# A change to a kernel

A Trainium2 kernel in Tile. Each change is traced through the code before it is run; then its result is given, and at the end why.

## The inputs

From the reference program:

~~~python
D_MODEL = 2048
BATCH = 1
SEQ = 1024
DEPTH = 1
GRID_W = 64
CTX_LEN = 256
N_MIXERS = 2
N_HEADS = 16
HEAD_DIM = D_MODEL // N_HEADS
NA_MAX_ROWS = 8
NA_COLS = 16
CONV_WIDTH = 3
N_EXPERTS = 16
EC_FACTOR = 2
D_FF_EXPERT = D_MODEL // 2
N_MOD = 6
RMS_EPS = 1e-6
NEG_INF = -1e30
N_CONV_LAYERS = (DEPTH + N_MIXERS - 1) // N_MIXERS
N_NA_LAYERS = DEPTH // N_MIXERS
kernel_name = "hybrid_shortconv_natten_ecmoe_dit"
_drawn_inputs = setup_inputs
def setup_inputs(seed: int = 0) -> dict:
    key = jax.random.key(seed)
    ks = jax.random.split(key, 20)
    D, F, E = D_MODEL, D_FF_EXPERT, N_EXPERTS
    nrm = jax.random.normal
    return {
        'x': nrm(ks[0], (BATCH, SEQ, D), jnp.float32),
        'c': nrm(ks[1], (BATCH, D), jnp.float32),
        'ctx': nrm(ks[2], (BATCH, CTX_LEN, D), jnp.float32),
        'c_ctx': nrm(ks[3], (D,), jnp.float32),
        'w_ada': nrm(ks[4], (DEPTH, D, N_MOD * D), jnp.float32) * (0.5 * D ** -0.5),
        'b_ada': nrm(ks[5], (DEPTH, N_MOD * D), jnp.float32) * 0.01,
        'norm_g': 1.0 + 0.02 * nrm(ks[6], (DEPTH, 2, D), jnp.float32),
        'conv_w_in': nrm(ks[7], (N_CONV_LAYERS, D, 3 * D), jnp.float32) * D ** -0.5,
        'conv_w': nrm(ks[8], (N_CONV_LAYERS, CONV_WIDTH, D), jnp.float32) * CONV_WIDTH ** -0.5,
        'conv_w_out': nrm(ks[9], (N_CONV_LAYERS, D, D), jnp.float32) * D ** -0.5,
        'attn_w_qkv': nrm(ks[10], (N_NA_LAYERS, D, 3 * D), jnp.float32) * D ** -0.5,
        'attn_w_out': nrm(ks[11], (N_NA_LAYERS, D, D), jnp.float32) * D ** -0.5,
        'attn_rpb': 0.1 * nrm(ks[12], (N_NA_LAYERS, N_HEADS, 2 * NA_MAX_ROWS - 1, 2 * NA_COLS - 1), jnp.float32),
        'w_router': nrm(ks[13], (DEPTH, D, E), jnp.float32) * D ** -0.5,
        'w1': nrm(ks[14], (DEPTH, E, D, F), jnp.float32) * D ** -0.5,
        'w3': nrm(ks[15], (DEPTH, E, D, F), jnp.float32) * D ** -0.5,
        'w2': nrm(ks[16], (DEPTH, E, F, D), jnp.float32) * F ** -0.5,
        'final_g': 1.0 + 0.02 * nrm(ks[17], (D,), jnp.float32),
    }
def setup_inputs(seed=0):
    import zlib
    import numpy as np
    out = dict(_drawn_inputs(seed))
    spreads = {}
    factors = {'b_ada': 3.645, 'norm_g': 3.933, 'final_g': 2.823}
    for name, (base, spread) in spreads.items():
        noise = np.random.default_rng([zlib.crc32(name.encode()), seed]).standard_normal(out[name].shape)
        drawn = base * np.exp(spread * noise) if base else spread * noise
        out[name] = __import__('jax').numpy.asarray(drawn.astype(out[name].dtype))
    for name, factor in factors.items():
        out[name] = (out[name] * factor).astype(out[name].dtype)
    return out
~~~

## The kernel

This version passes the check below. Parts that the changes do not touch are left out, as marked.

~~~python
from contextlib import ExitStack
import concourse.bass as bass
import concourse.tile as tile
from concourse import mybir
from concourse._compat import with_exitstack
F32 = mybir.dt.float32
F32R = mybir.dt.float32r
BF16 = mybir.dt.bfloat16
I32 = mybir.dt.int32
AF = mybir.ActivationFunctionType
OP = mybir.AluOpType
AX = mybir.AxisListType
P = 128
N = 1024
D = 2048
E = 16
F = 1024
CAP = 128
NC_ = N // P
# ... lines 20 to 27 stand in the diff
def hybrid_layer(ctx: ExitStack, tc: tile.TileContext, x, c, w_ada, b_ada, norm_g, w_in, w_conv, w_out,
                 w_router, w1, w3, w2, final_g, out):
    nc = tc.nc
# ... lines 31 to 46 stand in the diff
        return psum.tile([P, 512], F32, name="tr", tag="tr", bufs=2)
    mm = nc.tensor.matmul
    def v3(t, b=128):
        return t.rearrange("p (a b) -> p a b", b=b)
    def split(raw, hi=None, lo=None):
        hi = part("hi") if hi is None else hi
        lo = part("lo") if lo is None else lo
        nc.scalar.copy(hi, raw)
        nc.vector.tensor_sub(lo, raw, hi.bitcast(F32))
        return hi, lo
# ... lines 57 to 62 left out
    before = consts.tile([P, P], BF16, name="before")
    nc.vector.tensor_scalar(before, iot, 0.0, None, op0=OP.is_gt)
    ones_b = consts.tile([P, P], BF16, name="ones_b")
    nc.vector.memset(ones_b, 1.0)
    ones = consts.tile([P, 1], F32, name="ones")
    nc.vector.memset(ones, 1.0)
    ones_row = consts.tile([1, P], F32, name="ones_row")
    nc.vector.memset(ones_row, 1.0)
    mhalf = consts.tile([P, 1], F32, name="mhalf")
    nc.vector.memset(mhalf, -0.5)
    slot_ids = iot
# ... lines 74 to 80 stand in the diff
    nc.scalar.dma_start(rows[96:128], dram(b_ada, 0, [P, 32], [1, P]))
    wr = consts.tile([P, KD, E], F32, name="wr")
    nc.scalar.dma_start(wr, dram(w_router, 0, [E, P], [P * E, KD], [1, E]))
    cols = consts.tile([P, P], F32, name="cols")
    silu_c = consts.tile([P, KD], F32, name="silu_c")
    ng1, ng2 = cols[:, 16:32], cols[:, 32:48]
    ba1 = cols[:, 96:112]
# ... lines 88 to 94 stand in the diff
        ps = tr_bank()
        nc.tensor.transpose(ps[:, :P], rows, ident)
        nc.vector.tensor_copy(cols, ps[:, :P])
        nc.scalar.activation(silu_c, cols[:, 0:16], AF.Silu)
        nc.vector.tensor_scalar(cols[:, 112:128], cols[:, 112:128], 1.0, None, op0=OP.add)
        ps = tr_bank()
        nc.tensor.transpose(ps[:, :16], rows2, ident[:16, :16])
        nc.vector.tensor_copy(fgc, ps[:, :16])
    g2c = consts.tile([P, KD], F32, name="g2c")
    def spread(dst, col, b):
        ps = tr_bank()
        for i in range(4):
            nc.tensor.transpose(ps[:, i * P:(i + 1) * P], col[:, 4 * b + i:4 * b + i + 1].to_broadcast([P, P]), ident)
        nc.scalar.copy(dst, ps)
    G1 = consts.tile([P, KD], F32, name="G1")
# ... lines 110 to 209 stand in the diff
        nc.vector.tensor_scalar(v, v, 1.0 / D, EPS, op0=OP.mult, op1=OP.add)
        rsqrt(ss[:, c_, 3:4], v)
    def x_scale(c_):
# ... lines 213 to 229 stand in the diff
    columns()
    x_scale(0)
    for c_ in range(NC_):
        if c_ + 2 < NC_:
            x_stats(c_ + 2)
# ... lines 235 to 352 stand in the diff
    wo_n = [0, 0]
    def wo_load():
        i = wo_n[0]
# ... lines 356 to 362 stand in the diff
    def wo_split():
        i = wo_n[1]
        if i >= len(wo_seq):
            return
        wo[wo_seq[i]] = split(wraw.pop(i))
# ... lines 368 to 370 left out
    def z_load(pt, i):
        c0, n = PARTS[pt]
        t = slot(name="zraw")[:, :zk(pt) * n * P]
        nc.sync.dma_start(v3(t, n * P), zd[i * zk(pt):(i + 1) * zk(pt), :, c0 * P:(c0 + n) * P]
                          .rearrange("k p t -> p k t"))
        zraw[pt, i] = t
    def z_split(pt, i):
        raw = zraw.pop((pt, i))
        w = zk(pt) * PARTS[pt][1] * P
        if pt == 0 and i == 0:
            hi, lo = own("xg", F32R, "hi"), own("xg", F32R, "lo")
        else:
            hi, lo = slot(F32R, "hi"), slot(F32R, "lo")
        zhl[pt, i] = split(raw, hi[:, :w], lo[:, :w])
    def x_load(pt, q):
        c0, n = PARTS[pt]
        xq_t[pt, q] = []
        for i in range(0, n, 2):
            m = min(2, n - i)
            t = slot(name="xq")[:, :m * 512]
            nc.sync.dma_start(v3(t, 512), dram(x, (c0 + i) * P * D + q * 512, [D, P], [P * D, m], [1, 512]))
            xq_t[pt, q].append(t)
    pre = []
    for kp in range(7):
        pre.append((lambda kp=kp: z_load(0, kp)))
        if kp:
            pre.append((lambda kp=kp: z_split(0, kp - 1)))
        if kp in (1, 2, 3, 4):
            pre.append(wo_load)
        if kp in (4, 5):
# ... lines 401 to 439 stand in the diff
    rbias_row = consts.tile([1, E], F32, name="rbias_row")
    ps = tr_bank()
    for k in range(KD):
        mm(ps[:1, :E], S2[:, k:k + 1], wr[:, k], start=k == 0, stop=k == KD - 1)
    nc.vector.tensor_copy(rbias_row, ps[:1, :E])
    def spread_bias():
        ps = tr_bank()
        mm(ps[:, :E], ones_row, rbias_row, start=True, stop=True)
        nc.vector.tensor_copy(rbias, ps[:, :E])
    g1b = [own("y", name="g1b") for _ in range(2)]
    for i in range(2):
        nc.gpsimd.dma_start(g1b[i], mods[:, i * 1024:(i + 1) * 1024].to_broadcast([P, 1024]))
    x1d = [scratch.tile([N, 1024], F32, name=f"x1d{i}") for i in range(2)]
    accd = [scratch.tile([N, 1024], F32, name=f"accd{i}") for i in range(2)]
    def out_mm(bank, pt, i, q, k):
        kz, n = zk(pt), PARTS[pt][1]
        zh, zl = zhl[pt, k // kz]
        wh, wl = wo[pt, q, k // 2]
        zs = slice((k % kz) * n * P + i * P, (k % kz) * n * P + (i + 1) * P)
        ws = slice((k % 2) * 512, (k % 2 + 1) * 512)
        mm(bank, zh[:, zs], wh[:, ws], start=k == 0, stop=False)
        mm(bank, zh[:, zs], wl[:, ws], start=False, stop=False)
        mm(bank, zl[:, zs], wh[:, ws], start=False, stop=k == KD - 1)
    ss2 = consts.tile([P, NC_, 4], F32, name="ss2")
    r2 = consts.tile([P, NC_], F32, name="r2")
    aff = consts.tile([P, NC_, E], F32, name="aff")
# ... lines 466 to 468 left out
    def part_of(ch):
        pt = 0 if ch < 3 else 1 if ch < 6 else 2
        return pt, ch - PARTS[pt][0]
    def xblock(ch, q):
# ... lines 473 to 484 stand in the diff
        for dst in (x1d, accd):
            for i in range(0, n, 2):
                m = min(2, n - i)
                r0 = (c0 + i) * P
                nc.gpsimd.dma_start(dst[q // 2][r0:r0 + m * P, (q % 2) * 512:(q % 2 + 1) * 512]
                                    .rearrange("(c p) d -> p c d", p=P),
                                    v3(xq_t[pt, q][i // 2], 512))
    def out_transpose(ch, q):
        xq = xblock(ch, q)
# ... lines 494 to 500 stand in the diff
        pt, i0 = part_of(ch)
        if pt not in lbank:
            lbank[pt] = acc_bank()
        for i in range(4):
            k = 4 * q + i
            mm(lbank[pt][:, i0 * E:(i0 + 1) * E], xT[:, i * P:(i + 1) * P], wrp[:, k],
               start=i0 == 0 and k == 0, stop=k == KD - 1, skip_group_check=True)
    log_todo = []
    def router_step():
        if log_todo:
            out_logits(*log_todo.pop(0))
        if todo:
            t = todo.pop(0)
# ... lines 514 to 557 left out
        while key not in wo:
# ... lines 559 to 562 left out
    def out_part(pt, hooks):
        c0, n = PARTS[pt]
        kz = zk(pt)
        for q in range(4):
# ... lines 567 to 570 left out
            bk = [acc_bank() for _ in range(n)]
# ... lines 572 to 621 left out
    def down_chunks(e):
        for hf in range(2):
            for k in range(KF):
                chunks.append((w2, e * F * D + k * P * D + hf * 1024, D, False))
# ... lines 626 to 632 left out
    down_chunks(E - 1)
    def is_nat(i):
        return chunks[i][3]
# ... lines 636 to 647 stand in the diff
    def c_split():
        i = nsplit[0]
        if i >= len(chunks):
            return
        if not is_nat(i):
            chl[i] = split(craw.pop(i))
        nsplit[0] += 1
    rows_e, rank_ps, rank_n = {}, {}, {}
    def rank_rows(e, c0, c1):
        if c0 == 0:
            rows_e[e] = slot(name="arow")
        for b in range(c0 // 4, (c1 + 3) // 4):
            lo, hi = max(c0, 4 * b), min(c1, 4 * b + 4)
            ps = tr_bank()
            for ch in range(lo, hi):
                nc.tensor.transpose(ps[:, (ch - 4 * b) * P:(ch - 4 * b + 1) * P],
                                    aff[:, ch, e:e + 1].to_broadcast([P, P]), ident)
            nc.scalar.copy(rows_e[e][:, lo * P:hi * P], ps[:, (lo - 4 * b) * P:(hi - 4 * b) * P])
    def rank_part(e, src, t0, t1):
        if e not in rank_ps:
            rank_ps[e] = acc_bank()
# ... lines 669 to 675 stand in the diff
        if t1 > m:
            nc.vector.tensor_scalar(g[:, m * P:t1 * P], row[:, m * P:t1 * P], a, None, op0=OP.is_le)
        own = t0 <= src < t1
        if own:
            nc.vector.scalar_tensor_tensor(g[:, N:N + P], row[:, src * P:(src + 1) * P], a, before,
                                           op0=OP.is_equal, op1=OP.mult)
        todo_mm = [(t, g[:, t * P:(t + 1) * P]) for t in range(t0, t1)]
        if own:
            todo_mm.append((src, g[:, N:N + P]))
        def count():
            for t, w in todo_mm:
                mm(ps[:, t:t + 1], w, ones_b[:, :1], start=rank_n[e] == 0, stop=True, skip_group_check=True)
                rank_n[e] += 1
        rank_todo.append(count)
    rank_todo = []
# ... lines 691 to 704 stand in the diff
    for i, f in enumerate(top_rounds(0)):
        hooks.setdefault((1 + i // 8, 2 * (i % 8)), []).append(f)
    out_part(1, hooks)
    hooks = {(0, 1): [lambda: rms2(1)], (0, 12): [lambda: softmax(1)], (1, 0): [lambda: rank_rows(0, 0, 6)]}
    for c_ in range(6):
        hooks.setdefault((1, 2 * c_ + 2), []).append(lambda c_=c_: rank_part(0, c_, 0, 6))
        hooks.setdefault((1, 2 * c_ + 4), []).insert(0, rank_flush)
    for i, f in enumerate(top_rounds(1)):
        hooks.setdefault((2 + i // 9, 1 + i % 9), []).append(f)
    for q in range(4):
        for k in range(1, 16, 2):
            hooks.setdefault((q, k), []).append(lambda q=q, k=k: prefetch(1 if k % 4 == 3 else q // 3,
                                                                         K1 + max(0, 2 * (4 * q + k // 4 - 12))))
    aux = consts.tile([P, NC_, E, 6], F32R, name="aux")
# ... lines 719 to 740 left out
        ps = tr_bank()
# ... lines 742 to 746 left out
    def place_2():
        pt = tr_bank()
# ... lines 749 to 753 left out
        for m in range(2):
            mm(pf4[:, m], before, ge[:, m], start=True, stop=False)
            for t in range(1, NC_):
                mm(pf4[:, m, t:], ones_b, ge[:, m, :NC_ - t], start=False, stop=t == NC_ - 1)
        nb = need[:, None, :].to_broadcast([P, NC_, E])
# ... lines 759 to 763 left out
        nc.vector.scalar_tensor_tensor(pos_all, pos_all, 1.0, sel, op0=OP.add, op1=OP.mult)
        nc.vector.tensor_scalar(pos_all, pos_all, -1.0, None, op0=OP.add)
    info, xg, oh_t = {}, {}, {}
    def select(e):
        if e == 0:
# ... lines 769 to 775 stand in the diff
            nc.vector.tensor_tensor(v3(oh)[:, 4 * b:4 * b + 4], slot_ids[:, None, :].to_broadcast([P, 4, P]),
                                    pos[:, 4 * b:4 * b + 4, None].to_broadcast([P, 4, P]), op=OP.is_equal)
            for k in range(4 * b, 4 * b + 4):
                mm(ps[:, :6], oh[:, k * P:(k + 1) * P], aux[:, k, e], start=k == 0, stop=k == NC_ - 1)
        inf = mp.tile([P, 4], F32, name="inf", bufs=4)
        idx = mp.tile([P, 1], I32, name="idx", bufs=4)
# ... lines 782 to 785 left out
    def half_rows(name):
        return own(name)
    def gather(e):
        idx = info[e][1]
        xg[e] = [half_rows("xg") for _ in range(2)]
        for hf in range(2):
# ... lines 792 to 800 left out
    def xe_part(e, b, quick=False):
# ... lines 802 to 805 left out
        t, hi, lo = xe[e][b // 2]
        g = xg[e][b // 2]
        ps = tr_bank()
# ... lines 809 to 824 left out
        for i in range(4):
            k = 4 * b + i
            s = slice((k % 8) * P, (k % 8 + 1) * P)
            nc.scalar.activation(t[:, s], ps[:, i * P:(i + 1) * P], AF.Identity, bias=S2[:, k:k + 1],
                                 scale=G2[:, k:k + 1])
        s = slice((b % 2) * 512, (b % 2 + 1) * 512)
        split(t[:, s], hi[:, s], lo[:, s])
    def use_chunk(i, banks, sf, sh, sl, first, last):
        if is_nat(i):
            w = craw.pop(i)
            for b in range(2):
                mm(banks[b], sf, w[:, b * 512:(b + 1) * 512], start=first, stop=last)
            return
        wh, wl = chl.pop(i)
        for w, a, f, l in ((wh, sh, first, False), (wl, sh, False, False), (wh, sl, False, last)):
            for b in range(2):
# ... lines 841 to 847 stand in the diff
            nc.vector.tensor_mul(hm[:, s], ub[b], hm[:, s])
        hmid[e] = hm
    def hid_part(e, b):
        if b == 0:
            hT2[e] = (slot(F32R, "hh"), slot(F32R, "hl"))
        hh, hl = hT2[e]
        hm = hmid[e]
        ps = tr_bank()
        for i in range(4):
            nc.tensor.transpose(ps[:, i * P:(i + 1) * P], hm[:, (4 * b + i) * P:(4 * b + i + 1) * P], ident)
        s = slice(b * 512, (b + 1) * 512)
        nc.scalar.copy(hh[:, s], ps)
# ... lines 860 to 866 stand in the diff
        while nsplit[0] <= min(i + SL, len(chunks) - 1):
            c_split()
        for _ in range(2):
            if nload[0] - i < kcap(i):
                c_load()
        return i
    def seg_up(e, hooks):
        ab = [acc_bank() for _ in range(2)]
        ub = [acc_bank() for _ in range(2)]
        for k in range(KD):
            t, xh, xl = xe[e][k // 8]
            s = slice((k % 8) * P, (k % 8 + 1) * P)
            for bk in (ab, ub):
# ... lines 880 to 884 left out
    def seg_down(e, hooks, emit):
        hh, hl = hT2[e]
        for hf in range(2):
# ... lines 888 to 895 left out
    def y_evac(e, hf, yb):
        y = half_rows("y")
        for b in range(2):
            s = slice(b * 512, (b + 1) * 512)
            nc.vector.scalar_tensor_tensor(y[:, s], yb[b], info[e][0][:, 2:3], g2b[hf][:, s], op0=OP.mult, op1=OP.mult)
        return y
    def down_scatter(e, hooks):
        def emit(hf, yb):
            y = y_evac(e, hf, yb)
            nc.gpsimd.indirect_dma_start(out=accd[hf][:, :],
                                         out_offset=bass.IndirectOffsetOnAxis(ap=info[e][1][:, :1], axis=0),
                                         in_=y, in_offset=None, compute_op=OP.add)
        seg_down(e, hooks, emit)
    rank_rows(0, 6, 8)
    for c_ in (6, 7, 0, 1, 2, 3, 4, 5):
        rank_part(0, c_, 0 if c_ > 5 else 6, 8)
# ... lines 912 to 918 stand in the diff
        c_split()
# ... lines 920 to 926 stand in the diff
        h = {k: [] for k in range(KD)}
        if e < E:
            h[8].append(lambda: select(e))
# ... lines 930 to 933 left out
    h = {k: [] for k in range(KD)}
# ... lines 935 to 937 left out
    for i, f in enumerate(rounds):
# ... lines 939 to 941 left out
    h[11] += [lambda: select(1), lambda: gather(1)]
    h[15] += [lambda: gathered(1, 0), lambda: gathered(1, 1)]
    seg_up(0, h)
# ... lines 945 to 951 stand in the diff
    for e in range(E - 2):
        h = {k: [] for k in range(16)}
        h[3].append(lambda: gathered(e + 2, 0))
# ... lines 955 to 959 left out
    L = E - 1
    oht = slot(F32R, "oht")
    h = {k: [] for k in range(16)}
    h[3].append(lambda: hid_part(L, 0))
    h[4].append(lambda: hid_part(L, 1))
    def oht_part(b):
        ps = tr_bank()
# ... lines 967 to 977 left out
        for hf in range(2):
# ... lines 979 to 989 left out
    def combine_0(ch):
        bk = [acc_bank() for _ in range(2)]
# ... lines 992 to 996 left out
        sq = slot(name="sq")
        nc.scalar.activation(sq, t, AF.Square, accum_out=sf[:, ch, 0:1])
    def combine_1(ch):
        bk = [acc_bank() for _ in range(2)]
# ... lines 1001 to 1003 left out
        sq = slot(name="sq")
# ... lines 1005 to 1012 left out
    def finish_0(ch):
        r, bk = sf[:, ch, 4:5], mid.pop(ch)
# ... lines 1015 to 1069 left out
        args.append(nc.dram_tensor(name, a.shape, mybir.dt.from_np(a.dtype), kind="ExternalInput").ap())
# ... lines 1071 to 1075 left out
~~~

## The check

Each version is built for the chip and then run in the instruction-level simulator with its race detector on. The run must end, and the outputs must be finite and agree with the reference within bounds. A version can fail by a data race, a semaphore race, a deadlock, NaN or inf, wrong values, a read of memory that it has not written, or a refusal by the build. The simulator fills memory that was never written with NaN and refuses most reads of bytes that still belong to an earlier tile. Tile gives a tile its slot at its first write; tiles of one tag take their slots in the order in which the code first writes them, while other ready work may be reordered; a deadlock over slots is found when the kernel is built.

## Change 1, to the kernel above

~~~diff
--- before.py
+++ after.py
@@ -20,8 +20,8 @@
 KD = D // P
 KF = F // P
 EPS = 1e-6
-NSLOT = 32
-NPART = 10
+TAGS = {"s": 28, "p": 9, "w": 4, "c": 4, "a": 3}
+NQ = 4
 def dram(t, offset, *dims):
     return bass.AP(tensor=t.tensor, offset=t.offset + offset, ap=[list(d) for d in dims])
 @with_exitstack
@@ -31,16 +31,16 @@
     x = x.rearrange("b n d -> (b n) d")
     out = out.rearrange("b n d -> (b n) d")
     consts = ctx.enter_context(tc.tile_pool(name="consts", bufs=1))
-    slots = ctx.enter_context(tc.tile_pool(name="slots", bufs=NSLOT))
+    slots = ctx.enter_context(tc.tile_pool(name="slots", bufs=4))
     scratch = ctx.enter_context(tc.tile_pool(name="scratch", bufs=1, space=bass.MemoryType.DRAM))
     psum = ctx.enter_context(tc.tile_pool(name="psum", bufs=2, space=bass.MemoryType.PSUM))
     ctx.enter_context(tc.manual_schedule())
-    def slot(dtype=F32, name="s"):
-        return slots.tile([P, 1024], dtype, name=name, tag="s")
+    def slot(dtype=F32, name="s", tag="s"):
+        return slots.tile([P, 1024], dtype, name=name, tag=tag, bufs=TAGS[tag])
     def own(tag, dtype=F32, name=None):
-        return slots.tile([P, 1024], dtype, name=name or tag, tag=tag, bufs=2)
+        return slot(dtype, name or tag, {"y": "c", "xg": "w"}[tag])
     def part(name):
-        return slots.tile([P, 1024], F32R, name=name, tag="p", bufs=NPART)
+        return slot(F32R, name, "p")
     def acc_bank():
         return psum.tile([P, 512], F32, name="acc", tag="acc", bufs=6)
     def tr_bank():
@@ -74,7 +74,7 @@
     nc.gpsimd.iota(slot_ids, pattern=[[1, P]], base=0, channel_multiplier=0, allow_small_or_imprecise_dtypes=True)
     work = ctx.enter_context(ExitStack())
     wp = work.enter_context(tc.tile_pool(name="work", bufs=2))
-    rows = slot(name="rows")[:, :P]
+    rows = slot(name="rows", tag="w")[:, :P]
     nc.scalar.dma_start(rows[0:16], dram(c, 0, [P, 16], [1, P]))
     nc.scalar.dma_start(rows[16:48], dram(norm_g, 0, [P, 32], [1, P]))
     nc.scalar.dma_start(rows[48:96], dram(w_conv, 0, [P, 48], [1, P]))
@@ -88,7 +88,7 @@
     ba2 = cols[:, 112:128]
     def wc(i, j):
         return cols[:, 48 + 16 * i + j:49 + 16 * i + j]
-    rows2 = slot(name="rows2")[:16, :P]
+    rows2 = slot(name="rows2", tag="w")[:16, :P]
     nc.scalar.dma_start(rows2, dram(final_g, 0, [P, 16], [1, P]))
     fgc = consts.tile([P, KD], F32, name="fgc")
     def columns():
@@ -110,100 +110,101 @@
     S1 = consts.tile([P, KD], F32, name="S1")
     G2 = consts.tile([P, KD], F32, name="G2")
     S2 = consts.tile([P, KD], F32, name="S2")
-    ada1_acc, ada1_ps, ada1_raw, ada1_n = {}, {}, {}, [0]
-    def load_ada1(upto):
-        while ada1_n[0] < min(upto, 64):
-            i = ada1_n[0]
-            g, r = divmod(i, 8)
-            t = slot(name="wa")
+    wa_raw = {}
+    def wa_load(i, tag):
+        g, r = divmod(i, 8)
+        t = slot(name="wa", tag=tag)
+        if g < 8:
             for a in range(2):
                 nc.sync.dma_start(t[:, a * 512:(a + 1) * 512].rearrange("p (m b) -> p m b", m=2),
                                   dram(w_ada, (2 * r + a) * P * 6 * D + g * 256, [6 * D, P], [D, 2], [1, 256]))
-            ada1_raw[i] = t
-            ada1_n[0] += 1
-    def load_win(h):
-        n, half = divmod(h, 2)
-        j, part = divmod(n, 3)
-        col = (2, 1, 0)[part] * D + j * P
-        t = slot(name="wraw")
-        nc.sync.dma_start(v3(t), dram(w_in, half * 8 * P * 3 * D + col, [3 * D, P], [P * 3 * D, 8], [1, P]))
-        return t
-    xrow = []
-    for c_ in range(NC_):
-        xrow.append([slots.tile([P, 1024], F32, name="xrow", tag="p", bufs=NPART) if c_ < 5 else slot(name="xrow")
-                     for _ in range(2)])
-        for hf in range(2):
-            nc.sync.dma_start(xrow[c_][hf], x[c_ * P:(c_ + 1) * P, hf * 1024:(hf + 1) * 1024])
-    load_ada1(8)
-    raws, whl = {}, {}
-    hhi, hlo = [None] * KD, [None] * KD
-    def win_split(h):
-        whl[h] = split(raws.pop(h))
-    def conv_in_mm(banks, h, k8, first, last):
-        whi, wlo = whl[h]
-        k = (h % 2) * 8 + k8
-        ws, wl = whi[:, k8 * P:(k8 + 1) * P], wlo[:, k8 * P:(k8 + 1) * P]
-        for i, (w, hh) in enumerate(((ws, hhi[k]), (ws, hlo[k]), (wl, hhi[k]))):
-            for b in range(2):
-                mm(banks[b], w, hh[:, b * 512:(b + 1) * 512], start=first and i == 0, stop=last and i == 2)
-    banks = {}
-    def conv_k(k, n):
-        if n not in banks:
-            banks[n] = [acc_bank(), acc_bank()]
-        conv_in_mm(banks[n], 2 * n + k // 8, k % 8, k == 0, k == KD - 1)
-        if k % 8 == 7:
-            whl.pop(2 * n + k // 8)
-    def ada1_step(i):
+        else:
+            m, q = divmod(g, 4)
+            col = m * D + q * 512
+            if r == 0:
+                a = wp.tile([P, 512], F32, name="ada_acc") if g < 20 else slot(name="ada_acc", tag="w")[:, :512]
+                nc.gpsimd.memset(a, 0.0)
+                nc.gpsimd.dma_start(a[0:1], dram(b_ada, col, [512, 1], [1, 512]))
+                wa_acc[g] = a
+            nc.sync.dma_start(v3(t, 512), dram(w_ada, r * 2 * P * 6 * D + col, [6 * D, P], [P * 6 * D, 2], [1, 512]))
+        wa_raw[i] = t
+    wa_acc, wa_ps = {}, {}
+    def wa_step(i, on_pe=()):
         g, r = divmod(i, 8)
-        if r == 0:
-            ada1_acc[g] = wp.tile([P, 512], F32, name="ada_acc")
-            ada1_ps[g] = tr_bank()
-        acc, ps = ada1_acc[g], ada1_ps[g]
-        t = ada1_raw.pop(i).rearrange("p (a m) -> p a m", a=2)
-        on_pe = r in ADA_PE
-        for a in range(2 - on_pe):
+        if r == 0 and g < 8:
+            wa_acc[g] = wp.tile([P, 512], F32, name="ada_acc")
+            if on_pe:
+                wa_ps[g] = tr_bank()
+        acc = wa_acc[g]
+        t = v3(wa_raw.pop(i), 512)
+        for a in range(2):
             k = 2 * r + a
-            if k == 0:
+            if k in on_pe:
+                for b in range(4):
+                    mm(wa_ps[g][:, b:b + 1], t[:, a, b * P:(b + 1) * P], silu_c[:, k:k + 1],
+                       start=k == on_pe[0] and b == 0, stop=False, skip_group_check=True)
+            elif k == 0 and g < 8:
                 nc.vector.tensor_scalar(acc, t[:, a], silu_c[:, k:k + 1], None, op0=OP.mult)
             else:
                 nc.vector.scalar_tensor_tensor(acc, t[:, a], silu_c[:, k:k + 1], acc, op0=OP.mult, op1=OP.add)
-        if on_pe:
-            k = 2 * r + 1
-            for b in range(4):
-                mm(ps[:, b:b + 1], t[:, 1, b * P:(b + 1) * P], silu_c[:, k:k + 1],
-                   start=r == ADA_PE[0] and b == 0, stop=False, skip_group_check=True)
-        load_ada1(i + 1 + LA1)
-    ADA_PE = (1, 3, 5, 7)
-    LA1 = 9
-    def ada1_sum(g):
-        acc, ps = ada1_acc.pop(g), ada1_ps[g]
+    mods = scratch.tile([1, D], F32, name="mods")
+    def wa_sum(g):
+        acc = wa_acc.pop(g)
+        m, q = divmod(g, 4)
+        if m == 2:
+            ps = tr_bank()
+            mm(ps[0:1], ones, acc, start=True, stop=True)
+            row = acc[0:1]
+            nc.scalar.copy(row, ps[0:1])
+            nc.gpsimd.dma_start(mods[:, q * 512:(q + 1) * 512], row)
+            return
+        first = g not in wa_ps
+        ps = wa_ps.pop(g, None)
+        if first:
+            ps = tr_bank()
         for b in range(4):
-            mm(ps[:, b:b + 1], acc[:, b * P:(b + 1) * P], ones, start=False, stop=True, skip_group_check=True)
-    def ada1_finish(g):
-        ps = ada1_ps.pop(g)
-        d2 = slice(2 * g, 2 * g + 2)
-        nc.vector.tensor_add(S1[:, d2], ps[:, 0:2], ba1[:, d2])
-        nc.vector.tensor_add(G1[:, d2], ps[:, 2:4], ba2[:, d2])
-        nc.vector.tensor_mul(G1[:, d2], G1[:, d2], ng1[:, d2])
-    hT_todo = {}
-    def hT(j):
-        th = slot(name="hT")
-        if j < 2:
-            hi, lo = part("hi"), part("lo")
-        elif j < 4:
-            hi, lo = own("y", F32R, "hi"), own("xg", F32R, "lo")
+            mm(ps[:, b:b + 1], acc[:, b * P:(b + 1) * P], ones, start=first and b == 0, stop=True,
+               skip_group_check=True)
+        if g < 8:
+            d2 = slice(2 * g, 2 * g + 2)
+            nc.vector.tensor_add(S1[:, d2], ps[:, 0:2], ba1[:, d2])
+            nc.vector.tensor_add(G1[:, d2], ps[:, 2:4], ba2[:, d2])
+            nc.vector.tensor_mul(G1[:, d2], G1[:, d2], ng1[:, d2])
+            return
+        s = slice(4 * q, 4 * q + 4)
+        if m == 4:
+            nc.vector.scalar_tensor_tensor(G2[:, s], ps[:, :4], 1.0, ng2[:, s], op0=OP.add, op1=OP.mult)
         else:
-            hi, lo = slot(F32R, "hi"), slot(F32R, "lo")
-        nc.scalar.activation(hi, xT[j], AF.Identity, bias=S1[:, j:j + 1], scale=G1[:, j:j + 1])
-        nc.scalar.activation(th, xT[j], AF.Identity, bias=S1[:, j:j + 1], scale=G1[:, j:j + 1])
-        hhi[j], hlo[j] = hi, lo
-        eng = nc.gpsimd if j % 2 and j < KD - 2 else nc.vector
-        hT_todo[j] = lambda: eng.tensor_tensor(lo, th, hi.bitcast(F32), op=OP.subtract)
+            nc.vector.tensor_copy((S2 if m == 3 else g2c)[:, s], ps[:, :4])
+    wa_n = [32, 32]
+    def wa_ahead(n, upto):
+        while wa_n[0] < min(wa_n[1] + n, upto):
+            wa_load(wa_n[0], "a" if wa_n[0] < 160 else "s")
+            wa_n[0] += 1
+    def wa_next(upto, ahead):
+        i = wa_n[1]
+        if i >= upto:
+            return
+        wa_ahead(1, upto)
+        wa_step(i)
+        wa_n[1] += 1
+        if i % 8 == 7:
+            wa_sum(i // 8)
+        wa_ahead(ahead, upto)
+    xrow = []
+    for c_ in range(NC_):
+        xrow.append([slot(name="xrow") for _ in range(2)])
+        for hf in range(2):
+            nc.sync.dma_start(xrow[c_][hf], x[c_ * P:(c_ + 1) * P, hf * 1024:(hf + 1) * 1024])
+    LA1 = 8
+    for i in range(LA1):
+        wa_load(i, "s")
     ss = consts.tile([P, NC_, 4], F32, name="ss")
-    xT = [slot(name="xT") for _ in range(KD)]
+    xT = {}
+    xs = scratch.tile([8, P, N], F32, name="xs")
     def x_stats(c_):
         for hf in range(2):
-            sq = slot(name="sq")
+            sq = slot(name="sq", tag="w")
             nc.scalar.activation(sq, xrow[c_][hf], AF.Square, accum_out=ss[:, c_, hf:hf + 1])
         v = ss[:, c_, 2:3]
         nc.vector.tensor_add(v, ss[:, c_, 0:1], ss[:, c_, 1:2])
@@ -213,17 +214,21 @@
         for hf in range(2):
             nc.vector.tensor_scalar(xrow[c_][hf], xrow[c_][hf], ss[:, c_, 3:4], None, op0=OP.mult)
     def x_transpose(c_):
-        s = slice(c_ * P, (c_ + 1) * P)
         for q in range(4):
             ps = acc_bank()
             for i in range(4):
                 k = (4 * q + i) % 8
                 nc.tensor.transpose(ps[:, i * P:(i + 1) * P], xrow[c_][q // 2][:, k * P:(k + 1) * P], ident)
-            for i in range(4):
-                if q < 2 - c_ % 2:
-                    nc.scalar.copy(xT[4 * q + i][:, s], ps[:, i * P:(i + 1) * P])
-                else:
-                    nc.vector.tensor_copy(xT[4 * q + i][:, s], ps[:, i * P:(i + 1) * P])
+            if c_ % 2 == 0:
+                xT[q, c_ // 2] = slot(name="xT", tag="c" if q == 0 else "p" if q > 1 or c_ == 6 else "a")
+            t = v3(xT[q, c_ // 2], 256)[:, :, (c_ % 2) * P:(c_ % 2 + 1) * P]
+            if q == 1 or (q == 3 and c_ % 2):
+                nc.scalar.copy(t, v3(ps))
+            else:
+                nc.vector.tensor_copy(t, v3(ps))
+            if c_ % 2 and q > 1:
+                nc.gpsimd.dma_start(xs[4 * q - 8:4 * q - 4, :, (c_ - 1) * P:(c_ + 1) * P].rearrange("k p t -> p k t"),
+                                    v3(xT.pop((q, c_ // 2)), 256))
         xrow[c_] = None
     x_stats(0)
     x_stats(1)
@@ -235,118 +240,271 @@
         if c_ + 1 < NC_:
             x_scale(c_ + 1)
         x_transpose(c_)
-    def win_load3(half):
-        for n in range(3):
-            raws[2 * n + half] = load_win(2 * n + half)
-    win_load3(0)
-    for g in range(10):
-        for r in range(8):
-            if g < 8:
-                ada1_step(8 * g + r)
-            if r == 1 and 0 < g < 9:
-                ada1_sum(g - 1)
-                ada1_finish(g - 1)
-                for j in (2 * g - 2, 2 * g - 1):
-                    hT(j)
-            if r in (3, 4) and 0 < g < 9:
-                hT_todo.pop(2 * g - 5 + r)()
-            if g == 1 and 2 <= r < 5:
-                win_split(2 * r - 4)
-            if g == 4 and r == 7:
-                win_load3(1)
-            if 2 <= g and 1 <= r < 4:
-                k = 2 * (g - 2) + 1
-                conv_k(k, r - 1)
-            if g == 5 and 4 <= r < 7:
-                win_split(2 * r - 7)
-            if 0 < g < 9 and 5 <= r:
-                conv_k(2 * (g - 1), r - 5)
-        if g == 8:
-            for h in range(6, 9):
-                raws[h] = load_win(h)
-    mods = scratch.tile([1, D], F32, name="mods")
-    ada_units = [(m, q) for m in (2, 3, 4, 5) for q in range(4)]
-    ada_loads = [(u, kk) for u in range(len(ada_units)) for kk in range(8)]
-    ada_raw, ada_acc = {}, {}
-    def ada_load(i):
-        if i >= len(ada_loads):
+    S = {}
+    def cols_of(j):
+        return S1[:, j:j + 1], G1[:, j:j + 1]
+    def h_start(j):
+        out_ = []
+        for k in (2 * j, 2 * j + 1):
+            b, g = cols_of(k)
+            t = slot(name="hT", tag="s" if j < 2 else "c")
+            for i in range(4):
+                nc.scalar.activation(t[:, i * 256:(i + 1) * 256], v3(xT[k // 4, i], 256)[:, k % 4], AF.Identity,
+                                     bias=b, scale=g)
+            out_.append(t)
+        if j % 2:
+            for i in range(4):
+                xT.pop((j // 2, i))
+        return out_
+    def h_load(j):
+        out_ = []
+        for k in (2 * j, 2 * j + 1):
+            t = slot(name="hT", tag="c" if j % 2 else "a")
+            nc.sync.dma_start(t, xs[k - 8])
+            out_.append(t)
+        return out_
+    def h_again(j, tt):
+        for k, t in zip((2 * j, 2 * j + 1), tt):
+            b, g = cols_of(k)
+            nc.scalar.activation(t, t, AF.Identity, bias=b, scale=g)
+        return tt
+    def s_steps(j, tt, tag):
+        ev, od = tt
+        q = j % NQ
+        L, H = slice(0, 512), slice(512, 1024)
+        raw, tl = {}, {}
+        def two(name):
+            tl[name] = slot(F32R, "sh"), slot(F32R, "sl")
+            return tl[name]
+        def a11():
+            t = slot(F32R, "sa")
+            nc.scalar.copy(t[:, L], ev[:, L])
+            nc.vector.tensor_sub(t[:, H], ev[:, L], t[:, L].bitcast(F32))
+            S[1, q] = t[:, L], t[:, H]
+        def half(name, src, i, keys):
+            if i == 0:
+                two(name)
+            hi, lo = tl[name]
+            s = H if i else L
+            nc.scalar.copy(hi[:, s], src[:, s])
+            nc.vector.tensor_sub(lo[:, s], src[:, s], hi[:, s].bitcast(F32))
+            S[keys[i], q] = hi[:, s], lo[:, s]
+        def s12(i):
+            if i == 0:
+                raw[0] = slot(name="sr", tag=tag)
+                nc.vector.tensor_add(raw[0][:, L], ev[:, H], od[:, H])
+            else:
+                nc.vector.tensor_sub(raw[0][:, H], raw[0][:, L], ev[:, L])
+            half("12", raw[0], i, (5, 6))
+        def s34(i):
+            if i == 0:
+                raw[1] = slot(name="sr", tag=tag)
+                nc.vector.tensor_sub(raw[1][:, L], ev[:, L], ev[:, H])
+            else:
+                nc.vector.tensor_sub(raw[1][:, H], od[:, L], raw[0][:, H])
+            half("34", raw[1], i, (7, 3))
+        return [a11, lambda: s12(0), lambda: s12(1), lambda: half("o", od, 0, (2, 4)), lambda: s34(0),
+                lambda: s34(1), lambda: half("o", od, 1, (2, 4))]
+    ORDER = (1, 5, 6, 2, 7, 3, 4)
+    NU = 24
+    units = [(ph, jp, pt) for ph in range(2) for jp in range(8) for pt in range(3)]
+    wraw, parts = {}, {}
+    def w_load(u):
+        if u >= len(units):
             return
-        u, kk = ada_loads[i]
-        m, q = ada_units[u]
-        col = m * D + q * 512
-        if kk == 0:
-            a = wp.tile([P, 512], F32, name="ada_acc")
-            nc.gpsimd.memset(a, 0.0)
-            nc.gpsimd.dma_start(a[0:1], dram(b_ada, col, [512, 1], [1, 512]))
-            ada_acc[u] = a
-        t = slot(name="ada_raw").rearrange("p (a b) -> p a b", b=512)
-        nc.sync.dma_start(t, dram(w_ada, kk * 2 * P * 6 * D + col, [6 * D, P], [P * 6 * D, 2], [1, 512]))
-        ada_raw[i] = t
-    def ada_use(i):
-        if i < 0 or i >= len(ada_loads):
+        ph, jp, pt = units[u]
+        col = (2, 1, 0)[pt] * D + jp * 256
+        wraw[u] = []
+        for kh in range(2):
+            t = slot(name="wraw", tag="w")
+            nc.sync.dma_start(v3(t, 256), dram(w_in, (8 * ph + kh) * P * 3 * D + col,
+                                               [3 * D, P], [2 * P * 3 * D, NQ], [1, 256]))
+            wraw[u].append(t)
+    tsum = {}
+    def produce(u, s):
+        if u >= len(units):
             return
-        u, kk = ada_loads[i]
-        m, q = ada_units[u]
-        t, a = ada_raw.pop(i), ada_acc[u]
-        for r in range(2):
-            k = 2 * kk + r
-            nc.vector.scalar_tensor_tensor(a, t[:, r], silu_c[:, k:k + 1], a, op0=OP.mult, op1=OP.add)
-        if kk == 7:
-            sum_todo.append((u, a))
-    sum_todo = []
-    def ada_sum():
-        if not sum_todo:
-            return
-        u, a = sum_todo.pop()
-        m, q = ada_units[u]
-        ps = tr_bank()
-        if m == 2:
-            mm(ps[0:1], ones, a, start=True, stop=True)
-            row = a[0:1]
-            nc.scalar.copy(row, ps[0:1])
-            nc.gpsimd.dma_start(mods[:, q * 512:(q + 1) * 512], row)
+        w0, w1 = (t.rearrange("p (q n c) -> p q n c", q=NQ, n=2) for t in wraw[u])
+        b11, b12, b21, b22 = w0[:, :, 0], w0[:, :, 1], w1[:, :, 0], w1[:, :, 1]
+        p = ORDER[s]
+        if p in (5, 7):
+            t = slot(name="tsum", tag="p")
+            if p == 5:
+                tsum[u] = t
+            else:
+                tsum[u, 1] = t
+            src = v3(t[:, :512])
+            nc.vector.tensor_sub(src, b12 if p == 5 else b22, b11 if p == 5 else b12)
+        elif p == 6:
+            src = v3(tsum[u][:, 512:])
+            nc.vector.tensor_sub(src, b22, v3(tsum[u][:, :512]))
+        elif p == 4:
+            src = v3(tsum.pop((u, 1))[:, 512:])
+            nc.vector.tensor_sub(src, b21, v3(tsum.pop(u)[:, 512:]))
         else:
-            for i in range(4):
-                mm(ps[:, i:i + 1], a[:, i * P:(i + 1) * P], ones, start=True, stop=True)
-            s = slice(4 * q, 4 * q + 4)
-            if m in (3, 5):
-                nc.vector.tensor_copy((S2 if m == 3 else g2c)[:, s], ps[:, :4])
-            else:
-                nc.vector.scalar_tensor_tensor(G2[:, s], ps[:, :4], 1.0, ng2[:, s], op0=OP.add, op1=OP.mult)
+            src = {1: b11, 2: b21, 3: b22}[p]
+        t = part("wp")
+        hi, lo = t[:, :512], t[:, 512:]
+        nc.scalar.copy(v3(hi), src)
+        nc.vector.tensor_sub(v3(lo), src, v3(hi).bitcast(F32))
+        parts[u, p] = hi, lo
+        if s == 6:
+            wraw.pop(u)
+    def product(u, p, bank, qs, start):
+        wh, wl = parts[u, p]
+        for q in qs:
+            sh, sl = S[p, q]
+            c = slice(q * P, (q + 1) * P)
+            for i, (w, a) in enumerate(((wh, sh), (wh, sl), (wl, sh))):
+                mm(bank, w[:, c], a, start=start and q == qs[0] and i == 0, stop=q == qs[-1] and i == 2,
+                   skip_group_check=True)
+        if qs[-1] == NQ - 1:
+            parts.pop((u, p))
+    part_sums = scratch.tile([NU, 2, P, N], F32, name="psums")
     zd = scratch.tile([KD, P, N], F32, name="zd")
     conv = {}
-    def evac(n):
-        j, part = divmod(n, 3)
-        bk = banks.pop(n)
-        if part == 0:
-            u = slot(name="u")
-            for b in range(2):
-                nc.scalar.copy(u[:, b * 512:(b + 1) * 512], bk[b])
-            conv[j] = u
-        elif part == 1:
-            u = conv[j]
-            for b in range(2):
-                s = slice(b * 512, (b + 1) * 512)
-                nc.vector.tensor_mul(u[:, s], bk[b], u[:, s])
-            t = slot(name="cv")
-            nc.vector.tensor_scalar(t, u, wc(1, j), None, op0=OP.mult)
-            nc.vector.scalar_tensor_tensor(t[:, 1:], u[:, :N - 1], wc(0, j), t[:, 1:], op0=OP.mult, op1=OP.add)
-            nc.vector.scalar_tensor_tensor(t[:, :N - 1], u[:, 1:], wc(2, j), t[:, :N - 1], op0=OP.mult, op1=OP.add)
-            conv[j] = t
-        else:
-            t = conv.pop(j)
-            for b in range(2):
-                s = slice(b * 512, (b + 1) * 512)
-                nc.vector.tensor_mul(t[:, s], bk[b], t[:, s])
-            nc.gpsimd.dma_start(zd[j], t)
-    NH = 96
-    LA = 4
-    for h in range(9, 6 + LA):
-        raws[h] = load_win(h)
-    for h in (6, 7):
-        whl[h] = split(raws.pop(h), slot(F32R, "hi"), slot(F32R, "lo"))
-    for n in range(3):
-        evac(n)
+    def out_tiles(u):
+        tag = "a" if units[u][0] and units[u][2] == 2 else "c"
+        return slot(name="c1", tag=tag), slot(name="c2", tag=tag)
+    def unit_done(u, c1, c2):
+        ph, jp, pt = units[u]
+        if ph == 0:
+            for i, t in enumerate((c1, c2)):
+                nc.gpsimd.dma_start(part_sums[u, i], t)
+            return
+        for i, t in enumerate((c1, c2)):
+            nc.gpsimd.dma_start(t, part_sums[u - NU, i], accum_op=OP.add)
+        conv[pt] = c1, c2
+        if pt == 1:
+            late.extend([lambda: gate(jp), lambda: taps(jp, 0), lambda: taps(jp, 1)])
+        elif pt == 2:
+            late.append(lambda: emit(jp))
+    late = []
+    def gate(jp):
+        for i in range(2):
+            u, c = conv[0][i], conv[1][i]
+            nc.vector.tensor_mul(u, c, u)
+            nc.scalar.activation(c, u, AF.Copy, scale=wc(1, 2 * jp + i))
+    def taps(jp, i):
+        u, t, j = conv[0][i], conv[1][i], 2 * jp + i
+        nc.vector.scalar_tensor_tensor(t[:, 1:], u[:, :N - 1], wc(0, j), t[:, 1:], op0=OP.mult, op1=OP.add)
+        nc.vector.scalar_tensor_tensor(t[:, :N - 1], u[:, 1:], wc(2, j), t[:, :N - 1], op0=OP.mult, op1=OP.add)
+    def emit(jp):
+        for i in range(2):
+            t, b = conv[1][i], conv[2][i]
+            nc.vector.tensor_mul(t, b, t)
+            nc.gpsimd.dma_start(zd[2 * jp + i], t)
+    def steady(u, hooks):
+        c1, c2 = None, None
+        banks = {}
+        for s, p in enumerate(ORDER):
+            b = {1: "y", 5: "z", 6: "y", 2: "x", 7: "y", 3: "z", 4: "y"}[p]
+            if p in (1, 5, 2):
+                banks[b] = acc_bank()
+            bk = banks[b]
+            product(u, p, bk, range(NQ), p in (1, 5, 2))
+            if p == 1:
+                c1, c2 = out_tiles(u)
+            L, H = slice(0, 512), slice(512, 1024)
+            if p in (1, 5, 6, 4):
+                dst = {1: c1[:, L], 5: c2[:, H], 6: c2[:, L], 4: c1[:, H]}[p]
+                nc.scalar.copy(dst, bk)
+            else:
+                dst = {2: c1[:, L], 7: c2[:, H], 3: c2[:, L]}[p]
+                nc.vector.tensor_add(dst, bk, dst)
+            produce(u + 1, s)
+            if s == 6 and u + 3 != NU + 1:
+                w_load(u + 3)
+            for f in hooks.get(s, ()):
+                f()
+        unit_done(u, c1, c2)
+    wide_bank = {}
+    def wide_pair(u, q, prods=ORDER):
+        for p in prods:
+            if q == 0:
+                wide_bank[p] = tr_bank() if p == ORDER[-1] else acc_bank()
+            product(u, p, wide_bank[p], (q,), q == 0)
+    def wide_done(u):
+        L, H = slice(0, 512), slice(512, 1024)
+        c1, c2 = out_tiles(u)
+        bk = wide_bank
+        nc.scalar.copy(c1[:, L], bk[1])
+        nc.vector.tensor_add(c2[:, L], bk[6], c1[:, L])
+        nc.vector.tensor_add(c1[:, H], bk[7], c2[:, L])
+        nc.vector.tensor_add(c1[:, L], bk[2], c1[:, L])
+        nc.vector.tensor_add(c2[:, H], bk[5], c1[:, H])
+        nc.vector.tensor_add(c2[:, L], bk[5], c2[:, L])
+        nc.vector.tensor_add(c2[:, L], bk[3], c2[:, L])
+        nc.vector.tensor_add(c1[:, H], bk[4], c1[:, H])
+        bk.clear()
+        unit_done(u, c1, c2)
+    ON_PE = (1, 3, 5, 7, 9, 11, 12, 13, 14, 15)
+    todo_s = []
+    for g in range(5):
+        if g:
+            wa_sum(g - 1)
+            todo_s = s_steps(g - 1, h_start(g - 1), "s" if g < 3 else "c")
+        for r in range(8):
+            if g < 4:
+                wa_step(8 * g + r, ON_PE)
+                if 8 * g + r + LA1 < 32:
+                    wa_load(8 * g + r + LA1, "s")
+            if g == 0 and r == 4:
+                w_load(0)
+            if g == 1 and r == 4:
+                w_load(1)
+            if g == 1 and r > 0:
+                produce(0, r - 1)
+            if r > 1 - (g == 4) and todo_s:
+                todo_s.pop(0)()
+        while todo_s:
+            todo_s.pop(0)()
+        if g:
+            wide_pair(0, g - 1)
+    wa_ahead(2, 112)
+    wide_done(0)
+    for s in range(7):
+        produce(1, s)
+    w_load(2)
+    w_load(3)
+    goal = [32.0]
+    def background(rate, upto, ahead):
+        goal[0] = min(goal[0] + rate, upto)
+        while wa_n[1] < int(goal[0] + 1e-6):
+            wa_next(upto, ahead)
+    def run_late():
+        if late:
+            late.pop(0)()
+    def hooks_of(rate, upto, ahead):
+        h = {s: [lambda: background(rate, upto, ahead)] for s in range(7)}
+        for s in (3, 4, 5):
+            h[s].append(run_late)
+        return h
+    for u in range(1, NU - 1):
+        steady(u, hooks_of(80 / 150, 112, 2))
+    tt = [h_load(4), h_load(5)]
+    todo_s = []
+    for q in range(4):
+        wide_pair(NU - 1, q)
+        if q == 3:
+            wide_done(NU - 1)
+            for s in range(7):
+                produce(NU, s)
+        for f in s_steps(4 + q, h_again(4 + q, tt.pop(0)), "w"):
+            f()
+        if q < 2:
+            tt.append(h_load(6 + q))
+    w_load(NU + 1)
+    wa_ahead(1, 160)
+    for q in range(4):
+        wide_pair(NU, q)
+    wide_done(NU)
+    for s in range(7):
+        produce(NU + 1, s)
+    w_load(NU + 2)
+    w_load(NU + 3)
+    for u in range(NU + 1, 2 * NU - 1):
+        steady(u, hooks_of(48 / 146, 160, 1))
     PARTS = ((0, 3), (3, 3), (6, 2))
     wo_seq = [(pt, q, kp) for pt in range(3) for q in range(4) for kp in range(8)]
     wraw, wo, zraw, zhl, xq_t = {}, {}, {}, {}, {}
@@ -356,7 +514,7 @@
         if i >= len(wo_seq):
             return
         pt, q, kp = wo_seq[i]
-        t = slot(name="woraw")
+        t = slot(name="woraw", tag="a")
         nc.sync.dma_start(v3(t, 512), dram(w_out, 2 * kp * P * D + q * 512, [D, P], [P * D, 2], [1, 512]))
         wraw[i] = t
         wo_n[0] += 1
@@ -401,39 +559,22 @@
             pre.append(wo_split)
     pre.append(lambda: z_split(0, 6))
     pre.append(lambda: x_load(0, 0))
-    LAST = NH - 2
-    na = 0
-    for i in range(2):
-        ada_load(na + i)
-    for h in range(6, NH):
-        n, half = divmod(h, 2)
-        if h + LA < NH:
-            raws[h + LA] = load_win(h + LA)
-        for _ in range(2):
-            ada_load(na + 2)
-            ada_use(na)
-            na += 1
-        if h + 2 < NH:
-            win_split(h + 2)
-        if half == 0:
-            banks[n] = [acc_bank(), acc_bank()]
-        for k8 in range(8):
-            conv_in_mm(banks[n], h, k8, half == 0 and k8 == 0, half == 1 and k8 == 7)
-            if h >= LAST:
-                for _ in range(2):
-                    if pre:
-                        pre.pop(0)()
-        whl.pop(h)
-        ada_sum()
-        if half:
-            evac(n)
+    def pre_hook(n):
+        for _ in range(n):
+            if pre:
+                pre.pop(0)()
+    h = hooks_of(1, 160, 1)
+    for s in range(1, 7):
+        h[s].append(lambda s=s: pre_hook(4 if s > 2 else 2))
+    steady(2 * NU - 1, h)
+    while late:
+        late.pop(0)()
     while pre:
         pre.pop(0)()
     z_load(0, 7)
     work.close()
     mp = ctx.enter_context(tc.tile_pool(name="moe", bufs=2))
     p2 = ctx.enter_context(ExitStack())
-    big = p2.enter_context(tc.tile_pool(name="big", bufs=2))
     wrp = consts.tile([P, KD, E], F32, name="wrp")
     nc.vector.tensor_tensor(wrp, wr, G2[:, :, None].to_broadcast([P, KD, E]), op=OP.mult)
     rbias = consts.tile([P, E], F32, name="rbias")
@@ -473,12 +614,12 @@
         pt, i = part_of(ch)
         return xq_t[pt, q][i // 2][:, (i % 2) * 512:(i % 2 + 1) * 512]
     def out_evac(bank, ch, q):
-        t = big.tile([P, 512], F32, name="tmp")
+        t = slot(name="tmp", tag="c")[:, :512]
         nc.vector.tensor_mul(t, bank, g1b[q // 2][:, (q % 2) * 512:(q % 2 + 1) * 512])
         xq = xblock(ch, q)
         nc.vector.tensor_add(xq, t, xq)
     def out_square(ch, q):
-        t = big.tile([P, 512], F32, name="tmp")
+        t = slot(name="tmp", tag="c")[:, :512]
         nc.scalar.activation(t, xblock(ch, q), AF.Square, accum_out=ss2[:, ch, q:q + 1])
     def x1_store(pt, q):
         c0, n = PARTS[pt]
@@ -494,7 +635,7 @@
         ps = tr_bank()
         for i in range(4):
             nc.tensor.transpose(ps[:, i * P:(i + 1) * P], xq[:, i * P:(i + 1) * P], ident)
-        xT = big.tile([P, 512], F32, name="x1T")
+        xT = slot(name="x1T", tag="w")[:, :512]
         nc.scalar.copy(xT, ps)
         return xT
     def out_logits(ch, q, xT):
@@ -636,12 +777,12 @@
     craw, chl = {}, {}
     nload = [0]
     nsplit = [0]
-    def c_load(pool=None):
+    def c_load(tag="s"):
         i = nload[0]
         if i >= len(chunks):
             return
         src, off, stride, _ = chunks[i]
-        t = pool.tile([P, 1024], F32, name="craw", tag="e") if pool else slot(name="craw")
+        t = slot(name="craw", tag=tag)
         nc.sync.dma_start(t, dram(src, off, [stride, P], [1, 1024]))
         craw[i] = t
         nload[0] += 1
@@ -669,7 +810,7 @@
             rank_n[e] = 0
         ps, row = rank_ps[e], rows_e[e]
         a = aff[:, src, e:e + 1]
-        g = slots.tile([P, 2048], BF16, name="cmp", tag="s")
+        g = slots.tile([P, 2048], BF16, name="cmp", tag="s", bufs=TAGS["s"])
         m = min(max(src + 1, t0), t1)
         if m > t0:
             nc.vector.tensor_scalar(g[:, t0 * P:m * P], row[:, t0 * P:m * P], a, None, op0=OP.is_lt)
@@ -691,14 +832,18 @@
     def rank_flush():
         while rank_todo:
             rank_todo.pop(0)()
-    K0, K1, K, SL = 5, 22, 24, 3
+    K0, K1, K, SL = 5, 18, 22, 3
     K2, NR0 = 8, 3
     KG, KH = 12, 13
     def prefetch(n, limit):
         for _ in range(n):
             if nload[0] < limit:
                 c_load()
-    out_part(0, {(0, 5): [spread_bias]})
+    hooks = {(0, 5): [spread_bias]}
+    for q in range(4):
+        for k in range(1, 16, 2):
+            hooks.setdefault((q, k), []).append(lambda: wa_next(192, 2))
+    out_part(0, hooks)
     hooks = {(0, 1): [lambda: rms2(0)], (0, 12): [lambda: softmax(0)]}
     for q in range(3):
         hooks.setdefault((q, 13), []).append(lambda: prefetch(2, K0))
@@ -769,7 +914,7 @@
             pos = rank_ps.pop(e)[:, :NC_]
         else:
             pos = pos_all[:, :, e]
-        oh = slot(F32R, "oh")
+        oh = slot(F32R, "oh", "w")
         oh_t[e] = oh
         ps = tr_bank()
         for b in range(2):
@@ -841,7 +986,7 @@
                 mm(banks[b], a, w[:, b * 512:(b + 1) * 512], start=f, stop=l)
     hmid, hT2 = {}, {}
     def gate_up(e, ab, ub):
-        hm = slot(name="hm")
+        hm = slot(name="hm", tag="w")
         for b in range(2):
             s = slice(b * 512, (b + 1) * 512)
             nc.scalar.activation(hm[:, s], ab[b], AF.Silu)
@@ -860,7 +1005,7 @@
         nc.vector.tensor_sub(hl[:, s], ps, hh[:, s].bitcast(F32))
     step = [0]
     def kcap(i):
-        return 30 if i < 32 else 28 if i < 64 else K
+        return 26 if i < 32 else 24 if i < 64 else K
     def next_chunk():
         i = step[0]
         step[0] += 1
@@ -912,7 +1057,6 @@
         rank_flush()
     select(0)
     p2.close()
-    fin = ctx.enter_context(tc.tile_pool(name="fin", bufs=2))
     gather(0)
     rounds = top_rounds(2)
     for _ in range(SL):
@@ -920,7 +1064,7 @@
     for _ in range(NR0):
         rounds.pop(0)()
     for _ in range(2):
-        c_load(fin)
+        c_load("a")
     gathered(0, 0)
     xe_part(0, 0, True)
     def up_hooks(e):
@@ -945,7 +1089,7 @@
     for b in range(4):
         xe_part(1, b)
     h = up_hooks(2)
-    g2b = [fin.tile([P, 1024], F32, name="g2b", tag="e") for _ in range(2)]
+    g2b = [slot(name="g2b", tag="a") for _ in range(2)]
     for b in range(4):
         h[8 + b].append(lambda b=b: spread(g2b[b // 2][:, (b % 2) * 512:(b % 2 + 1) * 512], g2c, b))
     seg_up(1, h)
~~~

### Trace

1. Hunks in order.
- Constants: NSLOT/NPART become TAGS s28 p9 w4 c4 a3; NQ=4.
- `slot`, `own`, `part`: "y" maps to c, "xg" to w.
- rows, rows2: tag w.
- ada loading becomes `wa_load`/`wa_step`/`wa_sum`; mods is created earlier.
- `xrow` on s; sq on w; xT becomes quarter tiles on c, a, p, with k 8..15 stored to DRAM `xs`.
- The in-projection becomes a seven-product recursive form: `s_steps`, `produce`, `product`, `steady`, `wide_pair`; partial sums in DRAM `part_sums`; accumulating DMAs.
- woraw on a; the pre hooks move into the last `steady`.
- tmp on c, x1T on w; c_load takes a tag; cmp bufs; K1, K and kcap shrink; oh, hm on w; craw, g2b on a.

2. Space. Old tags: 32+10+2+2=46 slots, 184 KiB, plus big (two tags, 2 bufs, 2 KiB = 8) and later fin (8). New: 48 slots, 192 KiB, big and fin gone. The MoE phases keep their sum. The first phase gains 8 KiB beside `work`, whose only printed tile is 2×2 KiB; consts do not grow. The later phases carried the same 192 plus `mp`, so growth shows no overflow, though the left-out `mp` tiles prevent a full total.

3. Algebra. `w_load` takes rows (8ph+kh)P with stride 2P, so kh=0 is even k and kh=1 odd k; b11,b12 are even-k output blocks, b21,b22 odd. ev/od hold k=2j and 2j+1; L/H are token halves. S1=ev[H]+od[H], S2=S1-ev[L], S3=ev[L]-ev[H], S4=od[L]-S2; keys 5,6,7,3 agree. T1=b12-b11, T2=b22-T1, T3=b22-b12, T4=b21-T2. In `steady`, bank y runs P1, +P6, +P7, +P4; z runs P5, +P3; x is P2. c1[L]=P2+P1; c2[H]=P1+P6+P7+P5; c2[L]=P1+P6+P5+P3; c1[H]=P1+P6+P7+P4. These are the right four blocks. `wide_done` expands to the same sums.

4. PSUM flags. In `product` `start` is true only for p in (1,5,2), first q, i=0; later products add where bits are set. The Trainium skill's PSUM page says that bits stay set until the next `first_mm` and that a synchronised mid-group read is allowed; Tile orders the same-bank evacuation. In `wa_sum`, `start=first and b==0` clears the bank once, columns 1..3 overwrite. With ON_PE, k=1,b=0 clears, and the final ones-matmul adds.

5. Banks. `wide_pair` takes 6 acc and one tr. tr at g=0: wa_ps[0]; g=1: wa_ps[1], then wide P4 needs one, freed by `wa_sum(0)`. g=2: wa_ps[2] takes the slot of wa_ps[1]. The long-lived bank blocks one of two; free-pool allocation makes that enough. x_transpose's acc banks are freed by evacuation.

6. Tag p, first unit. xT[1,3] (c_==6) holds one p until `h_start(3)`. `produce(0)` writes P1,T,P5,P6,P2,T1,P7,P3: eight, total nine. Does P4 fit? T's last reader is `tensor_sub(src, b21, v3(tsum.pop(u)[:, 512:]))`, ahead of P4's first write, so T frees its slot. It fits exactly.

7. Tag s. Opening: 16 xrow+8 wa=24. g=2: 7+7 S, 2 hT, 2 raw, 8 wa =26. g=3: 14 S, wa falls to 5 by r=2 when `a11` first writes; end 21. g=4: 28, wa gone. Phase two writes the new S[.,q] after `wide_pair(23,q)` used the old.

8. Tags c and a early. xT[0,*] fill c until `h_start(1)`; xT[1,0..2] fill a until `h_start(3)`. g=3 needs c: 2 hT+2 raw=4. Then a is free for `wa_ahead(2,112)`. S1/G1 for k=2g-2,2g-1 come from `wa_sum(g-1)` before `h_start(g-1)`. Columns 8..15 need i up to 63; background reaches 112 at hook 150 of 154, before `h_again(4)`.

9. Tag w. Units u+2 and u+3 are the most held. u=22 skips w_load(25), so unit 24 holds two and raws of `s_steps(...,"w")` take two. At q=3 `produce(24)` frees its pair. Then 25 loads, and 26 and 27 both load once 25 is produced.

10. Phase-two c. conv[0] and conv[1] take four; the next pt=0 pair needs conv[0] free, and `taps(jp,1)` ran at s=5 of the pt=2 unit. The next pt=1 pair needs conv[1], released by `emit` at s=3 of the unit before. The dictionary keys are replaced in `unit_done`, after those late calls. a: pt=2 pair plus one wa =3, with ahead=1.

11. Accumulating DMA: `nc.gpsimd.dma_start(t, part_sums[u - NU, i], accum_op=OP.add)`. The DMA page puts accumulate on GpSimd's queue and warns of other accesses to those bytes; t's earlier writes and later `gate`/`emit` reads are on one Tile tile, so they are ordered. part_sums[u-NU] was stored a phase earlier.

12. Last unit, u=47, tag a: c1,c2 hold two until `emit`, so one slot is left. Pre order: zl0 zl1 | zs0 wo0 | zl2 zs1 wo1 zl3 | zs2 wo2 zl4 zs3 | wo3 ws0 ... Does wo1 wait for ever? Its slot comes from ws0 or emit. If SP ran strictly as written, zl3 would sit behind wo1, zs2 would wait for zl3, and ws0 follows zs2 on ScalarE: a cycle. But the check keeps order only within a tag and lets other ready work move; zl3 is tag s, which has 12 slots freed after P1 and P6. ws0 needs only wo0 and p slots. So wo1 need not block zl3, and no true dependency cycle exists. What `manual_schedule` fixes is not printed; this stays the main doubt.

13. z data. With `zk(0)` taken as 2 (its definition is left out; eight loads cover 16 blocks), zl_i reads jp=i; jp 6 is emitted at u=45, and zl7 is issued after the last `emit`. mods rows for g 8..11 are stored by i=95, before g1b. G2 and S2 (i<160) precede wrp; g2c (160..191) gets 32 hooks in `out_part(0)`; its accumulators avoid the closed pool by `if g < 20`.

14. Later tags. c: g1b 2+tmp 2. w: zhl[0,0] 2, plus one or two ada_acc and x1T, each released by work not needing the next. p: chunks i..i+3 make 8 of 9. s falls by four and kcap from 30 to 26. The look-ahead in `out_part` is left out.

15. Operands: F32R tiles are written by copy, subtract or, for `oh`, `is_equal` into F32R; GpSimd touches no PSUM; activation Copy takes a per-partition scale. Each new name is set before use; `wraw` is rebound before `steady(47)`, where `produce` and `w_load` return early.

16. Weighing. The algebra, flags and tag counts hold. The riskiest access is wo1's write into tag a; `zl3` on another tag being free to go ahead closes it, provided the order is not rigid. The forecast is a pass, with deadlock the leading alternative.

Verdict before the run: it passes the check (chance of passing: 62 in 100).

### Result

The version deadlocked.

~~~text
DeadlockException: Deadlock detected!
Tile woraw_7982 (needed by I-7983, InstDMACopy from kernel.py::518) is waiting for a slot of tag 'a' of pool 'slots' (bufs=3); all of that tag's slots are held by c1_7918, c2_7919, woraw_7956.
If the tiles on a line above must be live at the same time, raise bufs= for their tag or give some of them another tag.
  line 1216, in kernel: with tile.TileContext(nc) as tc:
~~~

## Trying a fix

Step 12 found it: woraw_7982 is wo1, woraw_7956 is wo0, and c1_7918 and c2_7919 are unit 47's pair; their order proved rigid. The first four loads need slots elsewhere. Tag w has a similar overlap: `wa_next(192, 2)` opens a second `ada_acc` before `wa_sum`.

~~~diff
--- before.py
+++ after.py
@@ -515,5 +515,5 @@
             return
         pt, q, kp = wo_seq[i]
-        t = slot(name="woraw", tag="a")
+        t = slot(name="woraw", tag="s" if i < 4 else "a")
         nc.sync.dma_start(v3(t, 512), dram(w_out, 2 * kp * P * D + q * 512, [D, P], [P * D, 2], [1, 512]))
         wraw[i] = t
@@ -843,5 +843,5 @@
     for q in range(4):
         for k in range(1, 16, 2):
-            hooks.setdefault((q, k), []).append(lambda: wa_next(192, 2))
+            hooks.setdefault((q, k), []).append(lambda: wa_next(192, 1))
     out_part(0, hooks)
     hooks = {(0, 1): [lambda: rms2(0)], (0, 12): [lambda: softmax(0)]}
~~~

Unit 47 releases four s slots after product 1 and eight more after product 6. With the four `woraw` tiles, tag s peaks at eleven of those twelve before product 3 frees eight more. One `ada_acc`, one `x1T` and `zhl[0, 0]` fill w's four slots exactly. No space is added. The left-out look-ahead in `out_part` and the tight later tags may hide another deadlock, so a pass is only somewhat likelier than a failure. Chance of passing: 60 in 100.

The patched version passed the check.

The run confirms that moving the first four `woraw` tiles to "s" clears the deadlock; the patched version was not run on a chip. That patch cures the fault and gives up keeping those four loads on "a". The `wa_next(192, 1)` hunk gives up one load of look-ahead; no run tested it alone, so its overlap on "w" is not proven harmful. The warning about `out_part` guessed at left-out lines.

## Why change 1 failed

The rule comes from the message: a tile waits until a holder of its tag is released, and here both releases, by `emit` and by the first `wo_split`, are written after loads that need more than the tag has. Before the change, `woraw` drew on the 32 slots of "s", so the last unit's output tiles and the four early loads never competed for three.

On a chip. The build stops while the instructions are being ordered, so no program exists and nothing reaches a chip.

The trace in hindsight. Step 12 went wrong. It found the place, the holders and, but for one link, the queue cycle, then dismissed them with "wo1 need not block zl3, and no true dependency cycle exists". That took the allowance that "other ready work may be reordered" as a promise that it would be, although `ctx.enter_context(tc.manual_schedule())` is printed and the step itself left its effect open.

A count in written order would have shown the trouble: `c1` and `c2` live until `emit`, and four loads come before the first `wo_split`, so six slots are asked of `"a": 3`. The step stopped at the second load and never formed that sum. Its "zs2 would wait for zl3" is also false: `z_split(0, 2)` takes the third z load, written before the second `woraw` load, and it is `z_split(0, 3)` that waits for zl3. With each engine kept in written order, the first `wo_split` and `emit` both stand behind that split, so the cycle closes there. Step 4 has a smaller slip that did not decide the run: `start` is limited to p in (1,5,2) only in `steady`, while `wide_pair` starts every product's own bank at q == 0.

Step 16 then said that the "tag counts hold", which is false for "a", and rested the pass on the same freedom, "provided the order is not rigid". The deciding sum that holds is the twelve s slots freed in step 12, which leave room for the four loads in the patched version.

To carry over. When a kernel under `manual_schedule` moves prefetch loads to a small tag, count in written order every tile of that tag first written before the first release, including output tiles whose last use is queued for later. Where the count exceeds the tag, ask whether the release can run without anything queued behind the waiting load; if it cannot, do not count on reordering to free the slot.
